# A change to a kernel

A Trainium2 kernel in raw Bass. Each change is traced through the code before it is run; then its result is given, and at the end why.

## The inputs

From the reference program:

~~~python
D_MODEL = 1024
BATCH = 1
SEQ = 256
DEPTH = 2
DEC_BATCH = 8
DEC_SEQ = 8
PAST_LEN = 256
PAGE_SIZE = 128
N_RET_LAYERS = DEPTH // 2
N_MOBA_LAYERS = DEPTH - N_RET_LAYERS
RET_HEADS = 4
RET_DK = D_MODEL // RET_HEADS
RET_DV = 2 * RET_DK
RET_VW = RET_HEADS * RET_DV
RET_CHUNK = 128
ROPE_BASE = 10000.0
MOBA_HEADS = 8
MOBA_HD = D_MODEL // MOBA_HEADS
MOBA_W = MOBA_HEADS * MOBA_HD
MOBA_BLOCK = 256
MOBA_TOPK = 3
MOBA_Q_BLOCK = 64
REL_BUCKETS = 32
REL_MAX_DIST = 128
EPS = 1e-6
kernel_name = "yoco_retention_moba_step"
_drawn_inputs = setup_inputs
def setup_inputs(seed: int = 0) -> dict:
    key = jax.random.key(seed)
    ks = jax.random.split(key, 20)
    n_pages = PAST_LEN // PAGE_SIZE
    n_used = DEC_BATCH * n_pages
    n_phys = n_used + n_used // 4
    def nrm(k, shape, scale):
        return jax.random.normal(k, shape, jnp.float32) * scale
    def gain(k, shape):
        return 1.0 + 0.02 * jax.random.normal(k, shape, jnp.float32)
    ret_in_w = 2 * RET_HEADS * RET_DK + 2 * RET_VW
    return {
        "x_prompt": nrm(ks[0], (BATCH, SEQ, D_MODEL), 1.0),
        "x_sample": nrm(ks[1], (DEC_BATCH, DEC_SEQ, D_MODEL), 1.0),
        "state_ret": nrm(ks[2], (N_RET_LAYERS, DEC_BATCH, RET_HEADS, RET_DK, RET_DV), RET_DK ** -0.5),
        "cache_k": nrm(ks[3], (n_phys, PAGE_SIZE, MOBA_HEADS, MOBA_HD), 1.0),
        "cache_v": nrm(ks[4], (n_phys, PAGE_SIZE, MOBA_HEADS, MOBA_HD), 1.0),
        "page_table": jax.random.permutation(ks[5], n_phys)[:n_used].reshape(DEC_BATCH, n_pages).astype(jnp.int32),
        "ret_norm_w": gain(ks[6], (N_RET_LAYERS, D_MODEL)),
        "ret_w_in": nrm(ks[7], (N_RET_LAYERS, D_MODEL, ret_in_w), D_MODEL ** -0.5),
        "ret_gn_w": gain(ks[8], (N_RET_LAYERS, RET_HEADS, RET_DV)),
        "ret_w_out": nrm(ks[9], (N_RET_LAYERS, RET_VW, D_MODEL), RET_VW ** -0.5),
        "kv_norm_w": gain(ks[10], (D_MODEL,)),
        "w_kv": nrm(ks[11], (D_MODEL, 2 * MOBA_W), D_MODEL ** -0.5),
        "k_norm_w": gain(ks[12], (MOBA_HD,)),
        "moba_norm_w": gain(ks[13], (N_MOBA_LAYERS, D_MODEL)),
        "moba_w_in": nrm(ks[14], (N_MOBA_LAYERS, D_MODEL, 2 * MOBA_W), D_MODEL ** -0.5),
        "q_norm_w": gain(ks[15], (N_MOBA_LAYERS, MOBA_HD)),
        "moba_w_out": nrm(ks[16], (N_MOBA_LAYERS, MOBA_W, D_MODEL), MOBA_W ** -0.5),
        "rel_bias": nrm(ks[17], (REL_BUCKETS, MOBA_HEADS), 0.5),
    }
def setup_inputs(seed=0):
    import zlib
    import numpy as np
    out = dict(_drawn_inputs(seed))
    spreads = {}
    factors = {'ret_gn_w': 5.472,
     'kv_norm_w': 2.907,
     'k_norm_w': 3.073,
     'moba_norm_w': 8.0,
     'q_norm_w': 8.0}
    for name, (base, spread) in spreads.items():
        noise = np.random.default_rng([zlib.crc32(name.encode()), seed]).standard_normal(out[name].shape)
        drawn = base * np.exp(spread * noise) if base else spread * noise
        out[name] = __import__('jax').numpy.asarray(drawn.astype(out[name].dtype))
    for name, factor in factors.items():
        out[name] = (out[name] * factor).astype(out[name].dtype)
    return out
~~~

## The kernel

This version passes the check below. Parts that the changes do not touch are left out, as marked.

~~~python
import math
from contextlib import ExitStack
import numpy as np
import concourse.bass as bass
from concourse import mybir
F32 = mybir.dt.float32
F32R = mybir.dt.float32r
I32 = mybir.dt.int32
ALU = mybir.AluOpType
ACT = mybir.ActivationFunctionType
AX = mybir.AxisListType
P = 128
D = 1024
KT = D // P
TP, TS = 256, 64
T = TP + TS
NSEQ, NEW = 8, 8
RH, DK, DV = 4, 256, 512
MH, HD = 8, 128
PAST, PAGE = 256, 128
NPG = PAST // PAGE
EPS = 1e-6
MASKED = -1e30
BUCKETS, MAX_DIST = 32, 128
CW = 2048
RAW = 3
NST = 8
NCP = 4
FAR = PAST + NEW - 1
LINE = 392
TOK = [(0, P), (P, P), (TP, TS)]
TILES = {"rq": 2, "rk": 2, "rv": 3, "rg": 2, "ro": 2, "mq": 2, "mk": 3, "mv": 3, "mg": 2, "mo": 3}
LOG_DECAY = [math.log1p(-(2.0 ** (-5 - h))) for h in range(RH)]
C_COS, C_SIN = 0, T
C_DS = 2 * T
C_QD = C_DS + RH * TS
C_KDP = C_QD + RH * TS
C_KDS = C_KDP + 2 * RH
C_SEL = C_KDS + RH
C_SB = C_SEL + TS
C_DT = C_SB
C_N = C_DT + RH * TP
def shape_constants():
    half = DK // 2
    inv = np.float32(10000.0) ** (-np.arange(half, dtype=np.float32) / half)
    pos = np.concatenate([np.arange(TP), PAST + np.tile(np.arange(NEW), NSEQ)]).astype(np.float32)
# ... lines 47 to 67 left out
    eye = np.concatenate([np.eye(P), np.ones((P, P)), np.where(own, 0, MASKED)], axis=1)
# ... lines 69 to 76 left out
def kp_banks(n):
    return (6, 7) if n % 2 else (3, 4)
def make_schedule():
    chunks, steps, use, used = [], [], {}, [0] * 8
    def fill(bank, *key):
        use[(*key, bank)] = used[bank]
        used[bank] += 1
# ... lines 84 to 135 left out
    def states(h):
        return [[("XC", h, 0)], [("UP", h, 0)], [("UP", h, 1)], [], [], [("XC", h, 1)], [("UP", h, 2)], [("UP", h, 3)]]
    for kt in range(KT):
# ... lines 139 to 152 left out
    def halves(g):
        return [(g[2 * n], g[2 * n + 1]) for n in range(len(g) // 2)]
# ... lines 155 to 170 left out
    for kt in range(KT + 1):
# ... lines 172 to 210 left out
def build(nc, a):
# ... lines 212 to 214 left out
    with ctx:
        def sb(name, shape, dt=F32, stack=ctx):
            return stack.enter_context(nc.sbuf_tensor(name, shape, dt))
        def sem(name):
            return ctx.enter_context(nc.semaphore(name))
        w_raw = sb("w_raw", [P, RAW, CW])
        w_hi = sb("w_hi", [P, 2, CW], F32R)
        w_lo = sb("w_lo", [P, 2, CW], F32R)
        xT = sb("xT", [P, KT, T])
        xn_hi = sb("xn_hi", [P, KT, T + TS], F32R)
        xn_lo = sb("xn_lo", [P, KT, T], F32R)
        ym_hi = sb("ym_hi", [P, KT, T], F32R)
        ym_lo = sb("ym_lo", [P, KT, T], F32R)
        scr = sb("scr", [P, KT, T])
        eye = sb("eye", [P, 2 * P + 4])
        ident, ones, own = eye[:, 0:P], eye[:, P:2 * P], eye[:, 2 * P:2 * P + 4]
        wcols = sb("wcols", [P, 48])
        eps = sb("eps", [P, 2])
        rsb = sb("rsb", [P, T])
# ... lines 234 to 237 left out
        W_RET, W_KV, W_MOBA, W_GN, W_Q = 0, 8, 16, 24, 40
        ret = ExitStack()
        def rb(name, shape, dt=F32):
            return sb(name, shape, dt, ret)
        st = rb("st", [P, NST, 2 * DV])
# ... lines 243 to 247 left out
        qz = rb("qz", [P, 2 * NSEQ * 32 + 16])
# ... lines 249 to 260 left out
        diag = gs.ap().rearrange("p e t -> p (e t)")[:, 0:3 * P].rearrange("p (t i) -> p t i", t=3)
# ... lines 262 to 265 left out
        wrow = spare[0:41, 0:P]
# ... lines 267 to 271 left out
        moba = ExitStack()
        def mb(name, shape, dt=F32):
            return sb(name, shape, dt, moba)
        cache = mb("cache", [P, NCP, D])
# ... lines 276 to 302 left out
        bank = [ctx.enter_context(nc.psum_tensor(f"bank{i}", [P, 512], F32)) for i in range(8)]
        v_rows = nc.dram_tensor("v_rows", (NSEQ, 4, NEW, DV), F32, kind="Internal").ap()
        k_rows = nc.dram_tensor("k_rows", (NSEQ, 4, NEW, DK), F32, kind="Internal").ap()
        one_line = nc.dram_tensor("bias_line", (MH, LINE), F32, kind="Internal").ap()
        scratch = nc.dram_tensor("bias_lines", (P, MH, LINE), F32, kind="Internal").ap()
        x_loaded = [sem(f"x_loaded{t}") for t in range(3)]
        const_loaded, cst_loaded = sem("const_loaded"), sem("cst_loaded")
        roots_done, diag_done, rms_done = sem("roots_done"), sem("diag_done"), sem("rms_done")
        w_loaded = [sem(f"w_loaded{i}") for i in range(RAW)]
        w_hi_done, w_lo_done = sem("w_hi_done"), sem("w_lo_done")
        bank_full = [sem(f"bank_full{i}") for i in range(8)]
        bank_read = [sem(f"bank_read{i}") for i in range(8)]
        eps_done = sem("eps_done")
        sq_done, sq_sum_done = sem("sq_done"), sem("sq_sum_done")
        unsplit_done = sem("unsplit_done")
        x_hi_done, x_lo_done = sem("x_hi_done"), sem("x_lo_done")
        rot_done = sem("rot_done")
        vs_hi_done, vs_lo_done = sem("vs_hi_done"), sem("vs_lo_done")
# ... lines 321 to 348 left out
        class Steps:
            def __init__(self, eng, s):
                self.eng, self.s, self.n = eng, s, 0
            def __call__(self, ins):
                ins.then_inc(self.s, 1)
                self.n += 1
            def wait(self):
                self.eng.wait_ge(self.s, self.n)
        def await_free(pe, b, *key):
            if use[(*key, b)]:
                pe.wait_ge(bank_read[b], use[(*key, b)])
        def await_full(eng, b, *key):
            eng.wait_ge(bank_full[b], use[(*key, b)] + 1)
        def await_read(eng, b, *key):
            eng.wait_ge(bank_read[b], use[(*key, b)] + 1)
        def await_ks(eng, n):
            if n < 0:
                return
            if n % 8 == 7:
                await_full(eng, 5, "PS", n // 8)
            else:
                eng.wait_ge(ks_done, n + 1 - (n + 1) // 8)
        def window(n, bb):
            return wide[:, n, 24 * bb:24 * bb + 32]
        hi_parts = [s for s in steps if s[0] in ("YA", "PG")]
        lo_parts = [s for s in steps if s[0] in ("YB", "PG")]
        def y_hi(*step):
            return 3 * KT + hi_parts.index(step) + 1
        def y_lo(*step):
            return 3 * KT + lo_parts.index(step) + 1
        def await_ret_over(eng):
            for s in range(RH * NSEQ - NST, RH * NSEQ):
                eng.wait_ge(st_stored[s % NST], 16 * (s // NST + 1))
            eng.wait_ge(fin_stored, 16 * RH)
            eng.wait_ge(y_lo_done, RH)
        def qz_at(d):
            flat = qz[:, 256 * d:256 * d + 272].rearrange("p (g x) -> p g x", x=136)
            return flat[:, :, 0:P].rearrange("p g (j m) -> p g j m", m=32)[:, :, :, 0:NEW]
        def y_now(h):
            return raw_qk.ap().rearrange("p a e t -> p (a e) t") if h == 2 else scr[:, 0:4, :]
        def y_parts(h):
            k0 = 4 * (h % 2)
            hi, lo = (ym_hi, ym_lo) if h < 2 else (xn_hi, xn_lo)
            return hi[:, k0:k0 + 4, 0:T], lo[:, k0:k0 + 4, :]
        def up_bank(b, d):
            return (6, 7, 3, 4)[2 * (b % 2) + d]
        def tile_use(kind, i):
            c = [k for k, x in enumerate(chunks) if x[0] == kind][i // TILES[kind]]
            return next((s[3], *s[:3]) for s in steps if s[:3] == ("TILE", c, i % TILES[kind]))
        def last_tile(c):
            return next((s[3], *s[:3]) for s in steps if s[:3] == ("TILE", c, TILES[chunks[c][0]] - 1))
        t2 = [(s[3], *s[:3]) for s in steps if s[0] == "TILE" and s[2] == 2 and chunks[s[1]][0] in ("rv", "mk", "mv", "mo")]
        def chunk_source(c):
            kind, h, i = chunks[c]
            if kind[0] == "r" and kind != "ro":
                col = {"rq": h * DK, "rk": RH * DK + h * DK, "rv": 2 * RH * DK + h * DV + i * 256,
                       "rg": 2 * RH * DK + RH * DV + h * DV + i * 256}[kind]
                return a["ret_w_in"][0].rearrange("(k p) n -> p k n", p=P)[:, :, col:col + 256]
            if kind == "ro":
                return a["ret_w_out"][0].rearrange("(k p) n -> p k n", p=P)[:, KT * h:KT * h + KT, 256 * i:256 * i + 256]
            src, off = {"mq": (a["moba_w_in"][0], 0), "mg": (a["moba_w_in"][0], D), "mk": (a["w_kv"], 0),
                        "mv": (a["w_kv"], D), "mo": (a["moba_w_out"][0], 0)}[kind]
            return src.rearrange("(k p) n -> p k n", p=P)[:, :, off + 256 * h:off + 256 * h + 256]
        def chunk_view(buf, c, s):
            return buf[:, s, :].rearrange("p (k n) -> p k n", n=256)
# ... lines 414 to 416 left out
        def out_rows(name):
            p, s = a[f"{name}_prompt"], a[f"{name}_sample"]
            if name != "y":
                p, s = p.rearrange("b t h d -> b t (h d)"), s.rearrange("b t h d -> b t (h d)")
            return [p[0, 0:P], p[0, P:TP], s.rearrange("b t d -> (b t) d")]
# ... lines 422 to 424 left out
        def _(sp):
            n_stored = [0]
            skew = MH * LINE - 1
            def store(dst, src):
                sp.dma_start(dst, src).then_inc(stored, 16)
                n_stored[0] += 16
            def load_chunk(c):
                if c >= nchunks:
                    return
                if c >= RAW:
                    sp.wait_ge(w_lo_done, 4 * (c - RAW + 1))
                sp.dma_start(chunk_view(w_raw, c, c % RAW), chunk_source(c)).then_inc(w_loaded[c % RAW], 16)
            def load_state(s):
                if s >= RH * NSEQ:
                    return
                if s >= NST:
                    sp.wait_ge(st_stored[s % NST], 16 * (s // NST))
                elif s < 3:
                    await_full(sp, KT - 1, "X", KT - 1)
                    sp.wait_ge(roots_done, 2)
                sp.dma_start(st[:, s % NST, :].rearrange("p (k e) -> p k e", k=2),
                             st_dram[s % NSEQ, s // NSEQ]).then_inc(st_loaded[s % NST], 16)
            def store_state(s):
                for d in range(2):
                    await_read(sp, up_bank(s, d), "UP", s // NSEQ, s % NSEQ // 2)
                sp.dma_start(st_out[s % NSEQ, s // NSEQ],
                             st[:, s % NST, :].rearrange("p (k e) -> p k e", k=2)).then_inc(st_stored[s % NST], 16)
            def load_pair(pair):
                load_state(2 * pair)
                load_state(2 * pair + 1)
            def store_pair(pair):
                store_state(2 * pair)
                store_state(2 * pair + 1)
            def load_page(n):
                m, vals = n % 16, n >= 16
                if n >= 16 + NCP:
                    sp.wait_ge(pv_done, n - 15 - NCP)
                elif n >= NCP:
                    await_full(sp, kp_banks(n - NCP)[1], "KP", n - NCP)
                page = sp.value_load(pages[0:1, m:m + 1], min_val=0, max_val=a["cache_k"].shape[0] - 1)
                src = a["cache_v"] if vals else a["cache_k"]
                sp.dma_start(cache[:, n % NCP, :], src[bass.ds(page, 1)].rearrange("o p h d -> p (o h d)"))\
                    .then_inc(cache_loaded[n % NCP], 16)
            sp.dma_start(eye[:, :], a["c_eye"]).then_inc(const_loaded, 16)
            for t, (c0, m) in enumerate(TOK):
                sp.dma_start(st[0:m, t, :], x_rows[t]).then_inc(x_loaded[t], 16)
            for r0, name, n in ((W_RET, "ret_norm_w", 8), (W_KV, "kv_norm_w", 8), (W_MOBA, "moba_norm_w", 8),
                                (W_GN, "ret_gn_w", 16), (W_Q, "q_norm_w", 1)):
                v = a[name]
                v = {1: lambda: v, 2: lambda: v.rearrange("a n -> (a n)"),
                     3: lambda: v.rearrange("a h n -> (a h n)")}[len(v.shape)]()
                sp.dma_start(wrow[r0:r0 + n, :], v.rearrange("(r p) -> r p", p=P)).then_inc(const_loaded, 16)
            load_chunk(0)
            sp.dma_start(cst[:, :], a["c_ret"][:, 0:C_SB]).then_inc(cst_loaded, 16)
            load_chunk(1)
            sp.dma_start(dt[:, :], a["c_ret"][:, C_DT:C_DT + TP]).then_inc(dt_loaded, 16)
            sp.dma_start(hot[:, :], a["c_hot"]).then_inc(table_loaded, 16)
            sp.dma_start(relb[:, :], a["rel_bias"]).then_inc(table_loaded, 16)
            for step in steps:
                kind = step[0]
                if kind == "CHUNK":
# ... lines 486 to 599 left out
        def _(pe):
            def close(mm, b):
                mm.then_inc(bank_full[b], 1)
            halves = {s for s in steps if s[0] == "HALF"}
            def project(step):
# ... lines 605 to 607 left out
                resumed = what == "TILE" and ("HALF", c, i, b) in halves
                if c == 0:
                    if i == 1:
                        return
                    tiles = [(0, b), (1, tile_use("rq", 1)[0])]
                    await_free(pe, *tile_use("rq", 1))
                if not resumed:
                    await_free(pe, b, "TILE", c, i)
                hi, lo = chunk_view(w_hi, c, c % 2), chunk_view(w_lo, c, c % 2)
                x_hi, x_lo = xn_hi[:, :, 0:T], xn_lo
                if kind in ("mq", "mg") or (kind, h) == ("ro", 0):
                    x_hi, x_lo = ym_hi, ym_lo
                first = {"rq": 8, "mq": 16, "mk": 24}.get(kind) if h == 0 and i == 0 and part == 0 else None
                stacked = kind in ("rv", "mk", "mv", "mo") and i == 2
                if stacked and h == 0 and part == 0 and not resumed:
                    pe.wait_ge(stack_done, {"rv": 1, "mk": 2, "mv": 2, "mo": 3}[kind])
                for k in range(KT // 2 if resumed else 0, KT // 2 if what == "HALF" else KT):
                    if i == 0 and k % 2 == 0:
                        pe.wait_ge(w_lo_done, 4 * c + k // 2 + 1)
                    if kind == "ro" and part == 0 and i == 0 and k % 4 == 0:
                        pe.wait_ge(y_lo_done, 2 * h + k // 4 + 1)
                    if stacked:
                        for n, w in enumerate((hi, lo)):
                            mm = pe.matmul(bank[b][:, 0:256], xn_hi[:, k, TP:T + TS], w[:, k, :],
                                           start=k == 0 and n == 0, stop=k == KT - 1 and n == 1)
                        continue
                    if first:
                        pe.wait_ge(x_lo_done, first - 8 + k + 1)
                    if kind == "mo" and h == 0 and i == 0:
                        pe.wait_ge(x_lo_done, y_lo("YB", k))
                    for n, (w, x) in enumerate(((hi, x_hi), (hi, x_lo), (lo, x_hi))):
                        flags = {"start": k == 0 and n == 0, "stop": k == KT - 1 and n == 2 and kind != "mo"}
# ... lines 640 to 653 left out
                                       start=False, stop=k == 1, skip_group_check=stacked)
                if kind in ("rv", "mk", "mv", "mo"):
                    close(mm, b)
            for step in steps:
                kind = step[0]
                if kind == "X":
                    for t in range(3):
                        pe.wait_ge(x_loaded[t], 16)
                    pe.wait_ge(const_loaded, 16 * 6)
                    for kt in range(KT):
                        if kt == 5:
                            pe.wait_ge(diag_done, 1)
                            for t, (c0, m) in enumerate(TOK):
                                mm = pe.matmul(bank[1 + t][:, 384:384 + m], ones[0:m, :], diag[0:m, t, 0:m],
                                               start=True, stop=True)
                            mm.then_inc(rms_done, 1)
                        for t, (c0, m) in enumerate(TOK):
                            mm = pe.transpose(bank[kt][:, c0:c0 + m], st[0:m, t, P * kt:P * kt + P], ident[0:m, 0:m])
                        if kt == 0:
                            mm = pe.transpose(bank[0][:, 384:425], wrow[:, :], ident[0:41, 0:41])
                        close(mm, kt)
                elif kind == "NS":
                    kt = step[1]
                    if kt == 0:
                        await_free(pe, 7, "NORM", 1)
                    pe.wait_ge(sq_done, RH + kt + 1)
                    mm = pe.matmul(bank[7][:, 0:T], ones, scr[:, kt, :], start=kt == 0, stop=kt == KT - 1)
                    if kt == KT - 1:
                        close(mm, 7)
# ... lines 683 to 897 left out
        def _(act):
            done = Steps(act, act_steps)
            n_half = [0]
            def lower_half(c, b):
                if n_half[0]:
                    await_read(act, *t2[n_half[0] - 1])
                n_half[0] += 1
                act.activation(half[:, :], bank[b][TS:P, 0:256], ACT.Copy).then_inc(half_done, 1)
            def split_hi(c, n):
                if c >= nchunks:
                    return
                if n == 0:
                    act.wait_ge(w_loaded[c % RAW], 16 * (c // RAW + 1))
                    if c >= 2:
                        await_full(act, *last_tile(c - 2))
                part = slice(CW // 4 * n, CW // 4 * (n + 1))
                act.activation(w_hi[:, c % 2, part], w_raw[:, c % RAW, part], ACT.Copy).then_inc(w_hi_done, 1)
            act.wait_ge(eps_done, 1)
            nk = 0
            for step in steps:
                kind = step[0]
                if kind == "WS":
                    split_hi(*step[1:])
                elif kind == "XC" and step[2] == 1:
                    await_full(act, 5, "UR", step[1])
# ... lines 923 to 927 left out
                elif kind == "W":
# ... lines 929 to 932 left out
                    act.activation(ym_hi[:, kt, :], xT[:, kt, :], ACT.Copy, scale=wcols[:, W_MOBA + kt:W_MOBA + kt + 1])\
                        .then_inc(x_hi_done, 1)
                elif kind == "SQ":
                    kt = step[1]
                    await_read(act, *tile_use("ro", KT + kt))
                    if kt == 0:
                        act.wait_ge(y_lo_done, RH)
                    act.activation(scr[:, kt, :], xT[:, kt, :], ACT.Square).then_inc(sq_done, 1)
                elif kind == "RMS":
                    await_full(act, 7, "NORM", 1)
                    act.activation(rsb[:, :], bank[7][:, 0:T], ACT.Sqrt, bias=eps[:, 0:1], scale=1.0 / D)\
                        .then_inc(bank_read[7], 1)
                elif kind == "NB":
# ... lines 946 to 948 left out
                    if kt == 0:
                        await_full(act, *tile_use("ro", 2 * KT - 1))
                    act.wait_ge(unsplit_done, KT + kt + 1)
                    act.activation(xn_hi[:, kt, 0:T], scr[:, kt, :], ACT.Copy).then_inc(x_hi_done, 1)
                elif kind == "ST":
                    n = step[1]
                    act.wait_ge(x_lo_done, (8, 24, 24 + MH + 1)[n])
                    if n:
                        await_full(act, *tile_use(*(("rv", 23), ("mv", 11))[n - 1]))
                    act.activation(xn_hi[:, :, T:T + TS], xn_lo[:, :, TP:T].bitcast(F32), ACT.Copy).then_inc(stack_done, 1)
                elif kind == "ME":
                    head = step[1]
# ... lines 961 to 972 left out
                elif kind == "X":
                    done(act.activation(rms[:, 3:4], eps[:, 0:1], ACT.Sqrt))
                    flat = scr.ap().rearrange("p k t -> p (k t)")
                    for t, (c0, m) in enumerate(TOK):
                        act.wait_ge(x_loaded[t], 16)
                        if t == 2:
                            done.wait()
                        done(act.activation(flat[0:m, D * (t % 2):D * (t % 2) + D], st[0:m, t, :], ACT.Square,
                                            accum_out=rms[0:m, t:t + 1]))
                    done.wait()
                    act.activation(rms[:, 0:2], rms[:, 0:2], ACT.Sqrt, bias=eps[:, 0:1], scale=1.0 / D).then_inc(roots_done, 1)
                    act.activation(rms[0:TS, 2:3], rms[0:TS, 2:3], ACT.Sqrt, bias=eps[0:TS, 0:1], scale=1.0 / D)\
                        .then_inc(roots_done, 1)
                elif kind == "NORM":
                    split_hi(0, 0)
                    split_hi(0, 1)
                    for kt in range(KT):
                        act.wait_ge(unsplit_done, kt + 1)
                        act.activation(xn_hi[:, kt, 0:T], scr[:, kt, :], ACT.Copy).then_inc(x_hi_done, 1)
                        if kt == 1:
                            split_hi(0, 2)
                            split_hi(0, 3)
                        act.activation(xT[:, kt, :], bank[kt][:, 0:T], ACT.Copy).then_inc(bank_read[kt], 1)
                elif kind == "TILE":
                    c, i, b = step[1:]
                    what, h, part = chunks[c]
                    if what in ("ro", "mq"):
                        continue
                    if what == "mo" and i == 1:
                        continue
                    if what == "mg":
# ... lines 1004 to 1007 left out
                        else:
                            act.wait_ge(gate_done, g - 1)
                        act.activation(th[:, g % 2, :], scr[:, g, :], ACT.Tanh, scale=0.5).then_inc(tanh_done, 1)
                        continue
                    await_full(act, b, *step[:3])
# ... lines 1013 to 1031 left out
                    elif what == "rg":
                        act.wait_ge(gated_done, h) if h else act.wait_ge(line_stored, 16)
                        act.activation(gs[:, 2 * part + i, :], bank[b][:, 0:T], ACT.Silu).then_inc(bank_read[b], 1)
                    elif what == "mk":
                        m = TOK[i][1]
# ... lines 1037 to 1074 left out
                elif kind == "OP":
                    h = step[1]
                    if h == 0:
                        act.wait_ge(x_lo_done, KT)
                    elif h < RH - 1:
                        act.wait_ge(y_lo_done, h)
# ... lines 1081 to 1093 left out
                elif kind == "GNA":
                    h = step[1]
                    await_read(act, 5, "FX", h)
                    act.activation(scr[:, 4:8, :], scr[:, 0:4, :], ACT.Square).then_inc(sq_done, 1)
                elif kind == "SS":
                    h = step[1]
# ... lines 1100 to 1158 left out
                elif kind == "YA":
# ... lines 1160 to 1162 left out
                    act.wait_ge(yf_done, h + 1)
                    act.activation(xn_hi[:, h, 0:TP], yf[:, h % 2, :], ACT.Copy).then_inc(x_hi_done, 1)
                elif kind == "PG":
                    await_read(act, 5, "YT")
                    await_full(act, *tile_use("mv", 11))
                    act.activation(xn_hi[:, :, TP:T], yfs[:, :, :], ACT.Copy).then_inc(x_hi_done, 1)
        @block.vector
        def _(dve):
            done = Steps(dve, dve_steps)
            def split_lo(c, n):
                if c >= nchunks:
                    return
                part = slice(CW // 4 * n, CW // 4 * (n + 1))
                dve.wait_ge(w_hi_done, 4 * c + n + 1)
                dve.tensor_tensor(w_lo[:, c % 2, part], w_raw[:, c % RAW, part], w_hi[:, c % 2, part].bitcast(F32),
                                  ALU.subtract).then_inc(w_lo_done, 1)
            def normed(kt, col, src):
                dve.scalar_tensor_tensor(scr[:, kt, :], src, wcols[:, col + kt:col + kt + 1], rsb[:, :],
                                         ALU.mult, ALU.mult).then_inc(unsplit_done, 1)
            n_half = [0]
            def upper_half(dst, b):
                n_half[0] += 1
                dve.wait_ge(half_done, n_half[0])
                return dve.tensor_tensor(dst, bank[b][0:TS, 0:256], half[:, :], ALU.add)
            nk = 0
            for step in steps:
# ... lines 1189 to 1191 left out
                elif kind == "X":
                    dve.wait_ge(roots_done, 1)
                    done(dve.reciprocal(rms[:, 0:2], rms[:, 0:2]))
                    dve.wait_ge(roots_done, 2)
                    done(dve.reciprocal(rms[0:TS, 2:3], rms[0:TS, 2:3]))
                    done.wait()
                    dve.wait_ge(const_loaded, 16 * 6)
                    for t, (c0, m) in enumerate(TOK):
                        ins = dve.tensor_scalar(diag[0:m, t, 0:m], ident[0:m, 0:m], rms[0:m, t:t + 1], None, ALU.mult)
                    ins.then_inc(diag_done, 1)
                    await_full(dve, 0, "X", 0)
                    done(dve.tensor_copy(wcols[:, 0:41], bank[0][:, 384:425]))
                elif kind == "NORM":
                    dve.wait_ge(rms_done, 1)
                    for t, (c0, m) in enumerate(TOK):
                        done(dve.tensor_copy(rsb[:, c0:c0 + m], bank[1 + t][:, 384:384 + m]))
                    done.wait()
                    split_lo(0, 0)
                    split_lo(0, 1)
                    for kt in range(KT + 1):
                        if kt < KT:
                            await_full(dve, kt, "X", kt)
                            normed(kt, W_RET, bank[kt][:, 0:T])
                        if kt == 2:
                            split_lo(0, 2)
                            split_lo(0, 3)
                        if kt:
                            dve.wait_ge(x_hi_done, kt)
                            dve.tensor_tensor(xn_lo[:, kt - 1, :], scr[:, kt - 1, :], xn_hi[:, kt - 1, 0:T].bitcast(F32),
                                              ALU.subtract).then_inc(x_lo_done, 1)
                elif kind == "W":
                    kt = step[1]
                    dve.wait_ge(x_hi_done, KT + kt + 1)
                    dve.scalar_tensor_tensor(ym_lo[:, kt, :], xT[:, kt, :], wcols[:, W_MOBA + kt:W_MOBA + kt + 1],
                                             ym_hi[:, kt, :].bitcast(F32), ALU.mult, ALU.subtract).then_inc(x_lo_done, 1)
                elif kind == "RMS":
                    await_read(dve, 7, "NORM", 1)
                    done(dve.reciprocal(rsb[:, :], rsb[:, :]))
                    done.wait()
                elif kind == "NB":
# ... lines 1232 to 1234 left out
                    if kt:
                        dve.wait_ge(x_hi_done, 2 * KT + kt)
                        dve.tensor_tensor(xn_lo[:, kt - 1, :], scr[:, kt - 1, :], xn_hi[:, kt - 1, 0:T].bitcast(F32),
                                          ALU.subtract).then_inc(x_lo_done, 1)
                elif kind == "ME":
                    head = step[1]
                    b = tile_use("mq", head)[0]
                    await_full(dve, *tile_use("mq", head))
                    if head >= 2:
                        dve.wait_ge(q_done, head - 1)
                    dve.tensor_tensor(ps[:, head % 2, :], bank[b][:, 0:T], rsb[:, :], ALU.mult).then_inc(bank_read[b], 1)
                elif kind == "TILE":
                    c, i, b = step[1:]
                    what, h, part = chunks[c]
                    if what == "ro":
                        n = 2 * part + i
                        await_full(dve, b, *step[:3])
                        if h:
                            await_read(dve, *tile_use("ro", n))
                        dve.tensor_tensor(xT[:, n, :], xT[:, n, :], bank[b][:, 0:T], ALU.add).then_inc(bank_read[b], 1)
                    elif what == "rv" and i == 2:
                        if h:
                            await_full(dve, 5, "OSI", h - 1)
                            dve.wait_ge(vs_lo_done, 2 * h)
                        upper_half(vs[:, 256 * part:256 * part + 256], b).then_inc(bank_read[b], 1)
                    elif what == "mv" and i == 2:
                        upper_half(mvs[0:TS, 256 * h:256 * h + 256], b).then_inc(bank_read[b], 1)
                    elif what == "mg":
                        await_full(dve, b, *step[:3])
                        dve.tensor_tensor(scr[:, 2 * h + i, :], bank[b][:, 0:T], rsb[:, :], ALU.mult).then_inc(bank_read[b], 1)
                    elif what == "mk":
                        m = TOK[i][1]
# ... lines 1267 to 1284 left out
                    elif what == "mo" and i == 1:
                        await_full(dve, b, *step[:3])
                        dve.wait_ge(rows_stored[h % 2], 48 * (2 + h // 2))
                        dve.tensor_copy(rows[0:TOK[i][1], h % 2, i, :], bank[b][0:TOK[i][1], 0:256]).then_inc(bank_read[b], 1)
                elif kind == "SC":
                    h = step[1]
                    await_full(dve, 5, *step)
                    if h == 0:
                        dve.wait_ge(cst_loaded, 16)
                    else:
                        await_full(dve, 7, "OP", h - 1)
# ... lines 1296 to 1318 left out
                elif kind == "GNA":
                    dve.wait_ge(sq_done, step[1] + 1)
                    done(dve.tensor_tensor(scr[:, 4:6, :], scr[:, 4:6, :], scr[:, 6:8, :], ALU.add))
                    done.wait()
                    dve.tensor_tensor(scr[:, 4, :], scr[:, 4, :], scr[:, 5, :], ALU.add).then_inc(sq_sum_done, 1)
                elif kind == "SG":
                    h = step[1]
# ... lines 1326 to 1374 left out
                elif kind == "SA":
# ... lines 1376 to 1394 left out
                    else:
                        done(ins)
                        done.wait()
                    dve.tensor_reduce(nmxs[:, p:p + 1], ps[:, p % 2, :], AX.X, ALU.max, negate=True).then_inc(sa_max, 1)
                    dve.wait_ge(sa_exp, p + 1)
                    done(dve.reciprocal(dens[:, p:p + 1], dens[:, p:p + 1]))
                    done.wait()
                    dve.tensor_scalar(ps[:, p % 2, :], ps[:, p % 2, :], dens[:, p:p + 1], None, ALU.mult).then_inc(sa_done, 1)
                elif kind == "A":
# ... lines 1404 to 1414 left out
                    dve.tensor_reduce(nmx[:, h % 2, 0:1], pp[:, h % 2, 0:TP], AX.X, ALU.max, negate=True)
                    dve.tensor_reduce(nmx[:, h % 2, 1:2], pp[:, h % 2, TP:TP + P], AX.X, ALU.max, negate=True).then_inc(a_max, 1)
                    dve.wait_ge(a_exp, h + 1)
                    done(dve.reciprocal(den[:, h % 2, :], den[:, h % 2, :]))
# ... lines 1419 to 1431 left out
                elif kind == "YB":
                    h = step[1]
                    dve.wait_ge(x_hi_done, y_hi("YA", h))
                    dve.tensor_tensor(xn_lo[:, h, 0:TP], yf[:, h % 2, :], xn_hi[:, h, 0:TP].bitcast(F32), ALU.subtract)\
                        .then_inc(x_lo_done, 1)
                elif kind == "PG":
                    await_full(dve, 5, "YT")
# ... lines 1439 to 1443 left out
                    ins.then_inc(bank_read[5], 1)
                    dve.wait_ge(x_hi_done, y_hi("PG"))
                    dve.tensor_tensor(xn_lo[:, :, TP:T], yfs[:, :, :], xn_hi[:, :, TP:T].bitcast(F32), ALU.subtract)\
                        .then_inc(x_lo_done, 1)
        @block.gpsimd
        def _(pool):
            done = Steps(pool, pool_steps)
            done(pool.memset(eps[:, 0:1], EPS))
            done(pool.memset(qz[:, :], 0.0))
            done.wait()
            pool.memset(eps[:, 1:2], EPS * HD).then_inc(eps_done, 1)
            cos, sin = cst[:, C_COS:C_COS + T], cst[:, C_SIN:C_SIN + T]
            for step in steps:
                kind = step[0]
                if kind == "TILE" and chunks[step[1]][0] in ("rq", "rk") and step[2] == 1:
                    c, i, b = step[1:]
                    what, h, _ = chunks[c]
                    qk = int(what == "rk")
                    if h == 0 and qk == 0:
                        pool.wait_ge(cst_loaded, 16)
                    for n in range(2):
                        await_read(pool, *tile_use(what, 2 * h + n))
                    if h:
                        await_full(pool, 5, "SC", h - 1)
                    x1, x2, dst = raw_qk[:, qk, 0, :], raw_qk[:, qk, 1, :], (qT, kT)[qk]
                    if done.n > 1:
                        done.wait()
                    if h:
                        pool.wait_ge(fin_stored, 16 * h)
                    for n, (x, tab, to) in enumerate(((x1, cos, rt[:, 0, :]), (x2, sin, rt[:, 1, :]), (x1, sin, x1), (x2, cos, x2))):
                        if n == 2:
# ... lines 1475 to 1479 left out
                    ins.then_inc(rot_done, 1)
                    pool.wait_ge(rot_done, 2 * h + qk + 1)
                elif kind == "TILE" and chunks[step[1]][0] == "rv" and step[2] == 2:
                    h, part = chunks[step[1]][1:]
                    cols = slice(256 * part, 256 * part + 256)
                    pool.wait_ge(vs_hi_done, 2 * h + part + 1)
                    pool.tensor_tensor(vs_lo[:, cols], vs[:, cols], vs_hi[:, cols].bitcast(F32), ALU.subtract)\
                        .then_inc(vs_lo_done, 1)
                elif kind == "KT":
                    pool.wait_ge(ks_hi_done, step[1] + 1)
                    pool.tensor_tensor(ks_lo[:, :], ks[:, :], ks_hi[:, :].bitcast(F32), ALU.subtract).then_inc(ks_lo_done, 1)
                    if step[1]:
                        await_full(pool, 5, "UR", step[1] - 1)
                    dec = cst[:, C_QD + TS * step[1]:C_QD + TS * step[1] + TS].rearrange("p (g j t) -> p g j t", g=2, j=4)
                    for d in range(2):
# ... lines 1495 to 1497 left out
                elif kind == "MB":
                    await_ret_over(pool)
                    pool.memset(wide[:, :, :], 0.0).then_inc(wide_cleared, 1)
                    pool.wait_ge(wide_cleared, 1)
                    pool.memset(mvs[TS:P, :], 0.0)
                    pool.memset(ptn[TS:P, :, :], 0.0).then_inc(pads_cleared, 1)
                    pool.wait_ge(pads_cleared, 1)
                    done(pool.memset(bn[:, :, :], MASKED))
                elif kind == "ME" and step[1] == MH - 1:
                    pool.wait_ge(bias_loaded, 16 * MH)
                    pool.wait_ge(const_loaded, 16 * 6)
                    done.wait()
                    for u in range(4):
                        at = TS // 2 * (u // 2)
                        ins = pool.tensor_tensor(bn[:, u, at:at + TS // 2].rearrange("p (b t) -> p b t", b=4),
                                                 bs[:, u % 2, PAST:PAST + NEW].rearrange("p (o t) -> p o t", o=1)
                                                 .broadcast_to((P, 4, NEW)),
                                                 own.rearrange("p (b o) -> p b o", o=1).broadcast_to((P, 4, NEW)), ALU.add)
                    ins.then_inc(bn_done, 1)
_OUTS = [("y_prompt", (1, TP, D)), ("y_sample", (NSEQ, NEW, D)),
# ... lines 1518 to 1520 left out
def kernel(**inputs):
# ... lines 1522 to 1527 left out
    for name, v in given.items():
        arrays[f"in_{name}"] = v
        aps[name] = nc.dram_tensor(f"in_{name}", v.shape, mybir.dt.from_np(v.dtype), kind="ExternalInput").ap()
    for name, shape in _OUTS:
        aps[name] = nc.dram_tensor(f"out_{name}", shape, F32, kind="ExternalOutput").ap()
# ... lines 1533 to 1536 left out
~~~

## The check

Each version is built for the chip and then run in the instruction-level simulator with its race detector on. The run must end, and the outputs must be finite and agree with the reference within bounds. A version can fail by a data race, a semaphore race, a deadlock, NaN or inf, wrong values, a read of memory that it has not written, or a refusal by the build. The simulator fills memory that was never written with NaN and refuses most reads of bytes that still belong to an earlier tile.

## Change 1, to the kernel above

~~~diff
--- before.py
+++ after.py
@@ -306,10 +306,10 @@
         one_line = nc.dram_tensor("bias_line", (MH, LINE), F32, kind="Internal").ap()
         scratch = nc.dram_tensor("bias_lines", (P, MH, LINE), F32, kind="Internal").ap()
         x_loaded = [sem(f"x_loaded{t}") for t in range(3)]
-        const_loaded, cst_loaded = sem("const_loaded"), sem("cst_loaded")
+        eye_loaded, wrow_loaded, cst_loaded = sem("eye_loaded"), sem("wrow_loaded"), sem("cst_loaded")
         roots_done, diag_done, rms_done = sem("roots_done"), sem("diag_done"), sem("rms_done")
         w_loaded = [sem(f"w_loaded{i}") for i in range(RAW)]
-        w_hi_done, w_lo_done = sem("w_hi_done"), sem("w_lo_done")
+        w_hi_done, w_lo_done, first_lo_done = sem("w_hi_done"), sem("w_lo_done"), sem("first_lo_done")
         bank_full = [sem(f"bank_full{i}") for i in range(8)]
         bank_read = [sem(f"bank_read{i}") for i in range(8)]
         eps_done = sem("eps_done")
@@ -361,6 +361,11 @@
             eng.wait_ge(bank_full[b], use[(*key, b)] + 1)
         def await_read(eng, b, *key):
             eng.wait_ge(bank_read[b], use[(*key, b)] + 1)
+        def await_lo(eng, c, n):
+            if c == 0 and n >= 2:
+                eng.wait_ge(first_lo_done, n - 1)
+            else:
+                eng.wait_ge(w_lo_done, 4 * c + n + 1 - (2 if c else 0))
         def await_ks(eng, n):
             if n < 0:
                 return
@@ -432,7 +437,7 @@
                 if c >= nchunks:
                     return
                 if c >= RAW:
-                    sp.wait_ge(w_lo_done, 4 * (c - RAW + 1))
+                    await_lo(sp, c - RAW, 3)
                 sp.dma_start(chunk_view(w_raw, c, c % RAW), chunk_source(c)).then_inc(w_loaded[c % RAW], 16)
             def load_state(s):
                 if s >= RH * NSEQ:
@@ -465,18 +470,14 @@
                 src = a["cache_v"] if vals else a["cache_k"]
                 sp.dma_start(cache[:, n % NCP, :], src[bass.ds(page, 1)].rearrange("o p h d -> p (o h d)"))\
                     .then_inc(cache_loaded[n % NCP], 16)
-            sp.dma_start(eye[:, :], a["c_eye"]).then_inc(const_loaded, 16)
             for t, (c0, m) in enumerate(TOK):
                 sp.dma_start(st[0:m, t, :], x_rows[t]).then_inc(x_loaded[t], 16)
-            for r0, name, n in ((W_RET, "ret_norm_w", 8), (W_KV, "kv_norm_w", 8), (W_MOBA, "moba_norm_w", 8),
-                                (W_GN, "ret_gn_w", 16), (W_Q, "q_norm_w", 1)):
-                v = a[name]
-                v = {1: lambda: v, 2: lambda: v.rearrange("a n -> (a n)"),
-                     3: lambda: v.rearrange("a h n -> (a h n)")}[len(v.shape)]()
-                sp.dma_start(wrow[r0:r0 + n, :], v.rearrange("(r p) -> r p", p=P)).then_inc(const_loaded, 16)
+                if t == 0:
+                    sp.dma_start(eye[:, :], a["c_eye"]).then_inc(eye_loaded, 16)
+            sp.wait_ge(x_loaded[0], 16)
             load_chunk(0)
+            load_chunk(1)
             sp.dma_start(cst[:, :], a["c_ret"][:, 0:C_SB]).then_inc(cst_loaded, 16)
-            load_chunk(1)
             sp.dma_start(dt[:, :], a["c_ret"][:, C_DT:C_DT + TP]).then_inc(dt_loaded, 16)
             sp.dma_start(hot[:, :], a["c_hot"]).then_inc(table_loaded, 16)
             sp.dma_start(relb[:, :], a["rel_bias"]).then_inc(table_loaded, 16)
@@ -611,6 +612,7 @@
                         return
                     tiles = [(0, b), (1, tile_use("rq", 1)[0])]
                     await_free(pe, *tile_use("rq", 1))
+                    pe.wait_ge(unsplit_done, 2)
                 if not resumed:
                     await_free(pe, b, "TILE", c, i)
                 hi, lo = chunk_view(w_hi, c, c % 2), chunk_view(w_lo, c, c % 2)
@@ -623,7 +625,7 @@
                     pe.wait_ge(stack_done, {"rv": 1, "mk": 2, "mv": 2, "mo": 3}[kind])
                 for k in range(KT // 2 if resumed else 0, KT // 2 if what == "HALF" else KT):
                     if i == 0 and k % 2 == 0:
-                        pe.wait_ge(w_lo_done, 4 * c + k // 2 + 1)
+                        await_lo(pe, c, k // 2)
                     if kind == "ro" and part == 0 and i == 0 and k % 4 == 0:
                         pe.wait_ge(y_lo_done, 2 * h + k // 4 + 1)
                     if stacked:
@@ -657,21 +659,28 @@
             for step in steps:
                 kind = step[0]
                 if kind == "X":
-                    for t in range(3):
+                    pe.wait_ge(eps_done, 1)
+                    for n in range(5):
+                        pe.matmul(bank[7][:, 0:TP], qz[:, 0:P], qz[:, 0:TP], start=True, stop=True)
+                    pe.wait_ge(eye_loaded, 16)
+                    for t, (c0, m) in enumerate(TOK):
                         pe.wait_ge(x_loaded[t], 16)
-                    pe.wait_ge(const_loaded, 16 * 6)
-                    for kt in range(KT):
-                        if kt == 5:
-                            pe.wait_ge(diag_done, 1)
-                            for t, (c0, m) in enumerate(TOK):
-                                mm = pe.matmul(bank[1 + t][:, 384:384 + m], ones[0:m, :], diag[0:m, t, 0:m],
-                                               start=True, stop=True)
-                            mm.then_inc(rms_done, 1)
-                        for t, (c0, m) in enumerate(TOK):
+                        for kt in range(KT):
                             mm = pe.transpose(bank[kt][:, c0:c0 + m], st[0:m, t, P * kt:P * kt + P], ident[0:m, 0:m])
-                        if kt == 0:
-                            mm = pe.transpose(bank[0][:, 384:425], wrow[:, :], ident[0:41, 0:41])
-                        close(mm, kt)
+                            if t == 2 and kt == 3:
+                                pe.wait_ge(wrow_loaded, 16 * 5)
+                                mm = pe.transpose(bank[3][:, 384:425], wrow[:, :], ident[0:41, 0:41])
+                            if t == 2 and kt < KT - 1:
+                                close(mm, kt)
+                    for n in range(6):
+                        pe.matmul(bank[7][:, 384:512], qz[:, 0:P], qz[:, 0:P], start=True, stop=True)
+                    pe.wait_ge(diag_done, 1)
+                    for t, (c0, m) in enumerate(TOK):
+                        mm = pe.matmul(bank[4 + t][:, 384:384 + m], ones[0:m, :], diag[0:m, t, 0:m], start=True, stop=True)
+                    mm.then_inc(rms_done, 1)
+                    for n in range(6):
+                        mm = pe.matmul(bank[7][:, 384:512], qz[:, 0:P], qz[:, 0:P], start=True, stop=True)
+                    close(mm, 7)
                 elif kind == "NS":
                     kt = step[1]
                     if kt == 0:
@@ -912,6 +921,12 @@
                         await_full(act, *last_tile(c - 2))
                 part = slice(CW // 4 * n, CW // 4 * (n + 1))
                 act.activation(w_hi[:, c % 2, part], w_raw[:, c % RAW, part], ACT.Copy).then_inc(w_hi_done, 1)
+            for r0, name, n in ((W_RET, "ret_norm_w", 8), (W_KV, "kv_norm_w", 8), (W_MOBA, "moba_norm_w", 8),
+                                (W_GN, "ret_gn_w", 16), (W_Q, "q_norm_w", 1)):
+                v = a[name]
+                v = {1: lambda: v, 2: lambda: v.rearrange("a n -> (a n)"),
+                     3: lambda: v.rearrange("a h n -> (a h n)")}[len(v.shape)]()
+                act.dma_start(wrow[r0:r0 + n, :], v.rearrange("(r p) -> r p", p=P)).then_inc(wrow_loaded, 16)
             act.wait_ge(eps_done, 1)
             nk = 0
             for step in steps:
@@ -984,15 +999,20 @@
                     act.activation(rms[0:TS, 2:3], rms[0:TS, 2:3], ACT.Sqrt, bias=eps[0:TS, 0:1], scale=1.0 / D)\
                         .then_inc(roots_done, 1)
                 elif kind == "NORM":
+                    def keep(kt):
+                        await_full(act, kt, "X", kt)
+                        act.activation(xT[:, kt, :], bank[kt][:, 0:T], ACT.Copy).then_inc(bank_read[kt], 1)
+                    for kt in range(3):
+                        keep(kt)
                     split_hi(0, 0)
                     split_hi(0, 1)
                     for kt in range(KT):
                         act.wait_ge(unsplit_done, kt + 1)
                         act.activation(xn_hi[:, kt, 0:T], scr[:, kt, :], ACT.Copy).then_inc(x_hi_done, 1)
-                        if kt == 1:
-                            split_hi(0, 2)
-                            split_hi(0, 3)
-                        act.activation(xT[:, kt, :], bank[kt][:, 0:T], ACT.Copy).then_inc(bank_read[kt], 1)
+                        if kt < 2:
+                            split_hi(0, 2 + kt)
+                        if kt >= 3:
+                            keep(kt)
                 elif kind == "TILE":
                     c, i, b = step[1:]
                     what, h, part = chunks[c]
@@ -1179,6 +1199,10 @@
             def normed(kt, col, src):
                 dve.scalar_tensor_tensor(scr[:, kt, :], src, wcols[:, col + kt:col + kt + 1], rsb[:, :],
                                          ALU.mult, ALU.mult).then_inc(unsplit_done, 1)
+            def lower(kt):
+                dve.wait_ge(x_hi_done, kt + 1)
+                dve.tensor_tensor(xn_lo[:, kt, :], scr[:, kt, :], xn_hi[:, kt, 0:T].bitcast(F32), ALU.subtract)\
+                    .then_inc(x_lo_done, 1)
             n_half = [0]
             def upper_half(dst, b):
                 n_half[0] += 1
@@ -1195,30 +1219,28 @@
                     dve.wait_ge(roots_done, 2)
                     done(dve.reciprocal(rms[0:TS, 2:3], rms[0:TS, 2:3]))
                     done.wait()
-                    dve.wait_ge(const_loaded, 16 * 6)
+                    dve.wait_ge(eye_loaded, 16)
                     for t, (c0, m) in enumerate(TOK):
                         ins = dve.tensor_scalar(diag[0:m, t, 0:m], ident[0:m, 0:m], rms[0:m, t:t + 1], None, ALU.mult)
                     ins.then_inc(diag_done, 1)
-                    await_full(dve, 0, "X", 0)
-                    done(dve.tensor_copy(wcols[:, 0:41], bank[0][:, 384:425]))
+                    await_full(dve, 3, "X", 3)
+                    done(dve.tensor_copy(wcols[:, 0:41], bank[3][:, 384:425]))
                 elif kind == "NORM":
                     dve.wait_ge(rms_done, 1)
                     for t, (c0, m) in enumerate(TOK):
-                        done(dve.tensor_copy(rsb[:, c0:c0 + m], bank[1 + t][:, 384:384 + m]))
+                        done(dve.tensor_copy(rsb[:, c0:c0 + m], bank[4 + t][:, 384:384 + m]))
                     done.wait()
-                    split_lo(0, 0)
-                    split_lo(0, 1)
-                    for kt in range(KT + 1):
-                        if kt < KT:
+                    for kt in range(KT):
+                        if kt < 3:
+                            await_read(dve, kt, "X", kt)
+                        else:
                             await_full(dve, kt, "X", kt)
-                            normed(kt, W_RET, bank[kt][:, 0:T])
-                        if kt == 2:
-                            split_lo(0, 2)
-                            split_lo(0, 3)
+                        normed(kt, W_RET, bank[kt][:, 0:T])
+                        if kt in (1, 3):
+                            split_lo(0, kt // 2)
                         if kt:
-                            dve.wait_ge(x_hi_done, kt)
-                            dve.tensor_tensor(xn_lo[:, kt - 1, :], scr[:, kt - 1, :], xn_hi[:, kt - 1, 0:T].bitcast(F32),
-                                              ALU.subtract).then_inc(x_lo_done, 1)
+                            lower(kt - 1)
+                    lower(KT - 1)
                 elif kind == "W":
                     kt = step[1]
                     dve.wait_ge(x_hi_done, KT + kt + 1)
@@ -1453,6 +1475,11 @@
             done.wait()
             pool.memset(eps[:, 1:2], EPS * HD).then_inc(eps_done, 1)
             cos, sin = cst[:, C_COS:C_COS + T], cst[:, C_SIN:C_SIN + T]
+            for n in range(2, 4):
+                part = slice(CW // 4 * n, CW // 4 * (n + 1))
+                pool.wait_ge(w_hi_done, n + 1)
+                pool.tensor_tensor(w_lo[:, 0, part], w_raw[:, 0, part], w_hi[:, 0, part].bitcast(F32), ALU.subtract)\
+                    .then_inc(first_lo_done, 1)
             for step in steps:
                 kind = step[0]
                 if kind == "TILE" and chunks[step[1]][0] in ("rq", "rk") and step[2] == 1:
@@ -1505,7 +1532,7 @@
                     done(pool.memset(bn[:, :, :], MASKED))
                 elif kind == "ME" and step[1] == MH - 1:
                     pool.wait_ge(bias_loaded, 16 * MH)
-                    pool.wait_ge(const_loaded, 16 * 6)
+                    pool.wait_ge(eye_loaded, 16)
                     done.wait()
                     for u in range(4):
                         at = TS // 2 * (u // 2)
~~~

### Trace

1. The hunks, in order.
   - Semaphores: `const_loaded` becomes `eye_loaded` and `wrow_loaded`; `first_lo_done` is new.
   - `await_lo(eng, c, n)` is new, over `w_lo_done` and `first_lo_done`.
   - `load_chunk` uses `await_lo(sp, c - RAW, 3)`, which guards `w_raw`.
   - SP preamble: `eye` goes after x tile 0, the wrow DMAs leave, a wait on `x_loaded[0]` arrives, and chunk 1 loads before `cst`.
   - PE `project`: `unsplit_done` 2 for chunk 0, and `await_lo` per k pair.
   - PE "X": warm-up matmuls in bank 7 from `qz`; transposes by t then kt; gains into bank 3; rms matmuls into banks 4, 5, 6.
   - ACT: five wrow DMAs; "NORM" gains `keep`, with banks 0 to 2 copied first.
   - DVE: `lower`; gains read from bank 3, rms from banks 4 to 6; `split_lo` only for parts 0 and 1.
   - Pool: `w_lo` parts 2 and 3 of chunk 0; `eye_loaded` in "ME".

2. Loads of constants. The five ACT DMAs add 80 to `wrow_loaded`, and PE waits `16 * 5`, the full total, before the wrow transpose. PE, DVE and Pool wait `eye_loaded` 16, from one DMA. The Trainium skill's DMA page says only the full count means all data landed, and every wait here asks for the full count. Whether an omitted line still names `const_loaded` cannot be seen.

3. Are warm-up operands written? Pool memsets `qz` (528 columns), runs `done.wait()`, then signals `eps_done`; PE waits `eps_done` 1. The matmuls read `qz[:, 0:P]` and `qz[:, 0:TP]`, columns 0 to 255. Their outputs, 256 or 128 fp32 columns, fit one bank.

4. Can warm-ups spoil bank 7? The first five write columns 0:256 before any transpose, and the transposes to 0:320 follow on PE. Later ones write 384:512. A `start=True` clears written bits but not data, as the Trainium skill's PSUM page states, and nothing later accumulates onto the transposes. `close(mm, 7)` comes only on the last warm-up, so `normed(7)` and `keep(7)` start after it.

5. Other banks in "X". Banks 0 to 6 close during t = 2, each once. Bank 3 closes after the wrow transpose, and DVE waits `await_full(dve, 3, "X", 3)` before copying 384:425. Banks 4 to 6 get the rms matmuls after their close. Could a reader collide? ACT reads only banks 0 to 2 early; its `keep(4)` follows `unsplit_done` 5. DVE reads banks 4 to 6 after `rms_done`. No reader meets that write.

6. ACT against DVE on banks 0 to 2. `keep(0)` copies bank 0 and raises `bank_read[0]`; DVE runs `await_read(dve, kt, "X", kt)` before `normed(kt)`, a wait for 1. For kt = 3 to 7 ACT waits `unsplit_done` kt + 1 before `keep(kt)`. Both directions are ordered.

7. Does the early `bank_read` free a bank too soon for PE? Chunk 0 waits `unsplit_done` 2, which covers `normed(0)` and `normed(1)`. Bank 2 is not covered by that wait. The chunk 0 loop waits `x_lo_done` up to 8, after every `normed`, so PE work after it is safe. Which two banks chunk 0 takes is decided in `make_schedule`, partly left out; the number 2 fits banks 0 and 1.

8. State loads into `st`. `load_state` for s = 0, 1, 2 waits bank 7 full and `roots_done` 2; bank 7 now fills after all transposes, and ACT's squares precede the roots. The overwrite is ordered.

9. Waiting cycle in "NORM"? ACT: keep 0, 1, 2; `split_hi(0,0)`, `(0,1)`; then unsplit 1, x_hi 1, `split_hi(0,2)`; unsplit 2, x_hi 2, `split_hi(0,3)`. DVE: normed 0, normed 1, `split_lo(0,0)` on `w_hi_done` 1, `lower(0)` on x_hi 1, normed 2, `lower(1)`, normed 3, `split_lo(0,1)` on `w_hi_done` 2, `lower(2)` on x_hi 3. Each awaited value precedes the waiter's own next signal. Pool waits `w_hi_done` 3, then 4. PE at k = 0, 2, 4, 6 waits `w_lo_done` 1, 2, then `first_lo_done` 1, 2. All are reached.

10. Counts. Chunk 0 gives `w_lo_done` 2; chunk 1 part 3 ends at 6, and `4 * 1 + 3 + 1 - 2` is 6. Chunk 3 part 0 waits 11, after 2 + 4 + 4 earlier increments, its own first. The counts agree. Pool's subtraction has SBUF operands and an F32R output, the form it already executes for `vs_lo`.

11. Reuse of `w_raw`: slot 0 holds chunk 0 and chunk 3. Before the change, chunk 3 waited `w_lo_done` 4, which proved all four subtractions had read slot 0. Now `await_lo(sp, 0, 3)` takes the branch `c == 0 and n >= 2` and waits only `first_lo_done` 2. That is two Pool increments. Does Pool's progress imply DVE's parts 0 and 1 were read?

12. Following the chain backward: `first_lo_done` 2 follows Pool's wait for `w_hi_done` 4, which follows ACT `split_hi(0,3)`, which follows ACT's wait for `unsplit_done` 2, which is DVE `normed(1)`. On DVE, `split_lo(0,0)` comes after `normed(1)`, and `split_lo(0,1)` after `normed(3)`. So `first_lo_done` 2 proves neither DVE read of `w_raw[:, 0, 0:1024]` complete. The ACT reads are proved by `w_hi_done` 4, and Pool's own reads by its increments. The DMA for chunk 3 writes all 2048 columns of slot 0.

13. Could another SP wait close it? The visible preamble waits only `x_loaded[0]`; chunk 2 has no guard; early `load_state` waits reach bank 7 full and `roots_done`, neither after `split_lo`. The body of SP's "CHUNK" step and its neighbours are left out, so a wait on later work ahead of chunk 3 cannot be excluded. No printed line supplies one. Chunk 4's guard, `w_lo_done` 6, does imply chunk 0's two DVE parts, but it comes one load too late.

14. Reuse of `w_hi` and `w_lo` slot 0 by chunk 2: ACT waits `last_tile(0)` full, after PE waited both semaphores for all four parts, so Pool and DVE have finished there. That reuse is closed, and it sets the `w_raw` case apart.

15. Weighing: the numerics, counts and PSUM ordering hold on the printed lines, and no deadlock appears. The one fault found is the chunk 3 DMA into `w_raw` slot 0, unordered with DVE's reads for `split_lo(0,0)` and `split_lo(0,1)`. The race detector should report it first, unless an omitted SP wait orders it. The forecast is a data race, held with moderate confidence.

Verdict before the run: it fails with a data race (chance of passing: 36 in 100).

### Result

The version failed with a data race.

~~~text
RaceCondition: Single-core race (core 0)
WRITE(w_raw) without proper synchronization with prior op READ(w_raw) which is DVE instruction #12, but this WRITE is only synchronized with DVE instructions through #11. The current op is SDMA packets on HWDGE queue of SP (qSPDynamicHW) engines 0,1,2,3,4,5,6,7,8,9,10,11,12,13,14,15 (#11 on engine 0).
Prior Instruction I-6607 : DVE TensorTensor wait:S[w_hi_done]>=1 out=[dt.float32r@w_lo_set:[[4096, 128], [1, 512]]] in=[dt.float32@w_raw_set:[[6144, 128], [1, 512]], dt.float32@w_hi_set:[[4096, 128], [1, 512]]] op=AluOpType.subtract  update:S[w_lo_done]++1
Current Instruction I-65 :  SP DMACopy wait:S[first_lo_done]>=2 out=[dt.float32@w_raw_set:[[6144, 128], [256, 8], [1, 256]]] in=[dt.float32@in_ret_w_in_set+2304:[[6144, 128], [786432, 8], [1, 256]]] queue=qSPDynamicHW mode=Copy oob_is_err=True cce_op=AluOpType.bypass single_packet=False ant_dge_precooked=True  update:S[w_loaded0]+=16
~~~

## Trying a fix

Steps 11 and 12 found this. Prior I-6607, DVE #12, is `split_lo(0, 0)` with `w_hi_done>=1`; current I-65 is chunk 3's load with `first_lo_done>=2`, synchronized only through DVE #11. It also needs `w_lo_done` 2, which covers both DVE parts.

~~~diff
--- before.py
+++ after.py
@@ -438,4 +438,6 @@
                     return
                 if c >= RAW:
+                    if c == RAW:
+                        sp.wait_ge(w_lo_done, 2)
                     await_lo(sp, c - RAW, 3)
                 sp.dma_start(chunk_view(w_raw, c, c % RAW), chunk_source(c)).then_inc(w_loaded[c % RAW], 16)
~~~

Chunk 3's load now waits for both DVE subtractions and both Pool ones, so every read of slot 0 is ordered before the write. Later chunks keep their cumulative count. A deadlock is not expected, since the DVE parts need only chunk 0 and the x and constant loads. The remaining risk is a hidden fault, such as the bank choice of chunk 0 or an omitted use of `spare`, which the first report could have masked. Chance of passing: 86 in 100.

The patched version passed the check.

The pass confirms, in simulation, that the added `w_lo_done` 2 orders chunk 3's load after both DVE reads; it also shows no deadlock or second fault. The patched version was not run on a chip. The patch cures the fault with no surplus order: only `c == RAW` gets the wait, and the change otherwise stays whole. No later reload needs it: from chunk 1 on, DVE subtracts all four parts, and the guard's `w_lo_done` count covers them. The forecast's fears about chunk 0's banks and `spare` rested on left-out lines and did not come true.

## Why change 1 failed

The deciding rule, from the Trainium skill's overview, is that engines run in parallel and only semaphores order them. Here ACT, DVE and Pool read slot 0 of `w_raw`, so its reload must be ordered after the reads of all three. `first_lo_done` 2 implies the reads of Pool and, through `w_hi_done` 4, those of ACT, but not those of DVE. Before the change `w_lo_done` 4 covered all four subtractions. A chip is exposed to overwritten weights as well; how often that would happen was not measured.

The trace in hindsight. The forecast was right, and steps 11 and 12 decided it. The message confirms `split_lo(0, 0)` against the chunk 3 load; `split_lo(0, 1)`, even later on DVE, had the same gap by the code, though the message does not name it.

Recounted, these numbers hold: 80 for `wrow_loaded`, 6 and 11 for `w_lo_done`, 2048 columns per slot.

Step 13 left open whether an omitted SP wait orders the load; the result settles that none does. Step 7 could only infer chunk 0's banks from the number 2, since the deciding lines are left out, and the patched version keeps that code. The pass of the patched version bears out, in simulation, the closings of steps 2 to 10.

To carry over. When part of a job moves to another engine with its own semaphore, check that each guard on reusing the shared source buffer is ordered after every engine's reads of it, by a wait of its own or through a chain of other waits; reaching the last part's count on one engine need not imply the earlier parts on another.
